# A change to a kernel

A Trainium2 kernel in Tile for eight cores. Each change is traced through the code before it is run; then its result is given, and at the end why.

## The inputs

From the reference program:

~~~python
D_MODEL = 1024
BATCH = 1
SEQ = 1024
DEPTH = 1
CHUNK = 64
W_LRU = D_MODEL
LRU_HEADS = 16
LRU_HEAD_DIM = W_LRU // LRU_HEADS
CONV_WIDTH = 4
LRU_C = 8.0
W_POOL = D_MODEL
POOL_WINDOWS = (2, 4, 8, 16)
POOL_GROUPS = len(POOL_WINDOWS)
POOL_GROUP_DIM = W_POOL // POOL_GROUPS
LN_EPS = 1e-5
DEEPNORM_ALPHA = (2.0 * DEPTH) ** 0.25
DEEPNORM_BETA = (8.0 * DEPTH) ** -0.25
IN_WIDTH = 2 * W_LRU + 2 * W_POOL + 2 * D_MODEL
kernel_name = "hybrid_rglru_multiscale_pool_gated"
~~~

The reference program's inputs, by name, type and shape, before any split over the cores:

~~~text
x: bfloat16 [1, 1024, 1024]
w_in: bfloat16 [1, 1024, 6144]
b_in: bfloat16 [1, 6144]
conv_w: bfloat16 [1, 4, 1024]
conv_b: bfloat16 [1, 1024]
w_rgate: bfloat16 [1, 16, 64, 64]
b_rgate: bfloat16 [1, 1024]
w_igate: bfloat16 [1, 16, 64, 64]
b_igate: bfloat16 [1, 1024]
lru_lambda: bfloat16 [1, 1024]
w_pool: bfloat16 [1, 4, 256, 256]
b_pool: bfloat16 [1, 1024]
pool_scale: bfloat16 [1, 1024]
w_proj_a: bfloat16 [1, 1024, 1024]
w_proj_b: bfloat16 [1, 1024, 1024]
w_out: bfloat16 [1, 1024, 1024]
b_out: bfloat16 [1, 1024]
ln_gain: bfloat16 [1, 1024]
ln_bias: bfloat16 [1, 1024]
~~~

## The kernel

This version passes the check below. Lines that stand in the diff are not repeated here, as marked.

~~~python
import numpy as np
import ml_dtypes
import concourse.bass as bass
from concourse import mybir
from concourse.libnrt import (
    PhysicalAddress, get_dma_mask_from_physical, logical_to_physical_core_id,
)
ALL = ("core_a", "core_b", "hbm")
F32 = mybir.dt.float32
BF = mybir.dt.bfloat16
ACT = mybir.ActivationFunctionType
ALU = mybir.AluOpType
GROUPS = [list(range(8))]
D = 1024
S = 1024
PH = 512
ALPHA = 2.0 ** 0.25
EPS = 1e-5 / (ALPHA * ALPHA)
XA, ZA, XB, ZB, GA, GB = range(6)
def input_shard_spec():
    return {
        "conv_w": (None, None, ALL),
        "conv_b": (None, ALL),
        "w_rgate": (None, ALL, None, None),
        "b_rgate": (None, ALL),
        "w_igate": (None, ALL, None, None),
        "b_igate": (None, ALL),
        "lru_lambda": (None, ALL),
        "w_pool": (None, ("core_a", "core_b"), None, "hbm"),
        "b_pool": (None, ALL),
        "pool_scale": (None, ALL),
    }
def _pool_table():
    table = np.zeros((8, 128, 272), np.float32)
    i = np.arange(128)[:, None]
    for core in range(8):
        win = 2 ** (1 + core // 2)
        j = np.arange(128)[None, :]
        lag = j - i
        inside = (lag >= 0) & (lag < win)
        table[core, :, 0:128] = inside / np.minimum(j + 1.0, win) - (lag == 0)
        table[core, :, 128:256] = inside / win - (lag == 0)
        j2 = np.arange(16)[None, :]
        lag2 = j2 + 128 - i
        table[core, :, 256:272] = ((lag2 >= 0) & (lag2 < win)) / win
    return table.astype(ml_dtypes.bfloat16)
def kernel(tc, ins, outs):
    nc = tc.nc
    out = outs[0]
    x = ins["x"][0]
    w_in = ins["w_in"][0].rearrange("(k p) c -> p k c", p=128)
    PE, AC, VE, SP = (mybir.EngineType.PE, mybir.EngineType.Activation,
                      mybir.EngineType.DVE, mybir.EngineType.SP)
    ptab = nc.inline_tensor(_pool_table(), name="pool_band")
    import contextlib
    with contextlib.ExitStack() as es:
        cst = es.enter_context(tc.sbuf_pool(name="cst", bufs=1))
        wrk = es.enter_context(tc.sbuf_pool(name="wrk", bufs=2))
        ps_t = es.enter_context(tc.psum_pool(name="ps_t", bufs=2))
        ps_m = es.enter_context(tc.psum_pool(name="ps_m", bufs=6))
        def mm_tile(name):
            return ps_m.tile([128, 512], F32, name=name, tag="mm")
        ident = cst.tile([128, 128], BF, name="ident")
        nc.gpsimd.memset(ident[:], 0.0)
        nc.gpsimd.affine_select(
            out=ident[:], in_=ident[:], compare_op=ALU.not_equal, fill=1.0,
            base=0, pattern=[[-1, 128]], channel_multiplier=1,
        )
        wz = cst.tile([128, 512], BF, name="wz")
# ... lines 70 to 76 stand in the diff
        wraw = cst.tile([128, 2, 64], BF, name="wraw")
        band = cst.tile([128, 272], BF, name="band")
# ... lines 79 to 87 stand in the diff
        w_o = cst.tile([128, 8, D], BF, name="w_o")
        def load_x(b):
            nc.sync.dma_start(out=x_nat[:, b], in_=x[b * 128:(b + 1) * 128, :])
        for i, n in enumerate(("conv_b", "b_rgate", "b_igate", "lru_lambda")):
            nc.gpsimd.dma_start(out=small1[i:i + 1, :], in_=ins[n][:, :])
        for gi, n in enumerate(("w_rgate", "w_igate")):
            nc.gpsimd.dma_start(out=wraw[:, gi], in_=ins[n][0].rearrange("h d e -> (h d) e"))
        nc.gpsimd.dma_start(out=small2[0:1, :], in_=ins["b_pool"][:, :])
        nc.gpsimd.dma_start(out=small2[1:2, :], in_=ins["pool_scale"][:, :])
        nc.gpsimd.dma_start(out=bo_row[:], in_=ins["b_out"][:, :])
        pid_a = nc.scalar.partition_id()
        nc.scalar.dma_start(
            out=small[0:6, :],
            in_=ins["b_in"][0].rearrange("(s c) -> s c", s=6)[:, bass.ds(pid_a * 128, 128)],
        )
        nc.scalar.dma_start(
            out=w_sec[XA][:], in_=w_in[:, :, bass.ds(pid_a * 128 + XA * D, 128)])
        nc.scalar.dma_start(
            out=w_xb[:], in_=w_in[:, :, bass.ds((pid_a // 2) * 256 + XB * D, 256)])
        with tc.manual_schedule(engines={SP}):
            load_x(0)
            load_x(1)
            load_x(2)
# ... lines 111 to 160 stand in the diff
        convb, b_r, b_i, lam, b_pl, p_sc = (cv[:, 10 + i:11 + i] for i in range(6))
        h_r, h_i, h_za, h_zb, h_ga, h_gb = (hv[:, i:i + 1] for i in range(6))
        nabs, e1, w1, l1, c1, m1, p4, n4 = (sp[:, i:i + 1] for i in range(8))
        def ftile(name):
            return wrk.tile([128, PH], F32, name=name, tag="f", bufs=10)
        def btile(name):
            return wrk.tile([128, 512], BF, name=name, tag="b", bufs=8)
        def t_mm(b):
            if b in (2, 3):
                pt = ps_m.tile([128, D], BF, name=f"pxt{b}", tag="mm")
            else:
                pt = ps_t.tile([128, D], BF, name=f"pxt{b}", tag="tr")
            for k in range(8):
                nc.tensor.transpose(
# ... lines 175 to 189 stand in the diff
            nc.vector.tensor_copy(cv[:, 10:14], pst[:])
        def consts_lam_a():
            nc.vector.tensor_scalar(m1, lam, -1.0, 0.0, ALU.mult, ALU.max)
            nc.vector.scalar_tensor_tensor(nabs, lam, -1.0, lam, ALU.mult, ALU.min)
            nc.scalar.activation(e1, nabs, ACT.Exp)
            nc.vector.tensor_scalar(w1, e1, 1.0, None, ALU.add)
            nc.scalar.activation(l1, w1, ACT.Ln)
        def consts_lam_b():
            nc.vector.scalar_tensor_tensor(c1, w1, 1.0, e1, ALU.subtract, ALU.subtract)
            nc.vector.reciprocal(rw[:], w1)
            nc.vector.tensor_tensor(c1, c1, rw[:], ALU.mult)
            nc.vector.tensor_tensor(l1, l1, c1, ALU.subtract)
            nc.vector.tensor_tensor(l1, l1, m1, ALU.add)
            nc.vector.tensor_scalar(p4, l1, 4.0, None, ALU.mult)
            nc.vector.tensor_scalar(n4, l1, -4.0, None, ALU.mult)
        def consts_halves():
            for col, srcb in enumerate((b_r, b_i, b_sec[ZA], b_sec[ZB], b_sec[GA], b_sec[GB])):
                nc.vector.tensor_scalar(hv[:, col:col + 1], srcb, 0.5, None, ALU.mult)
        def consts_wg():
            for gi in range(2):
                for h in range(2):
                    blk = slice(h * 64, (h + 1) * 64)
                    nc.gpsimd.tensor_copy(wg[blk, gi, blk], wraw[blk, gi])
        def consts_b():
            pst = ps_t.tile([128, 2], BF, name="pst2", tag="tr")
            nc.tensor.transpose(pst[:], small2[:], ident[0:2, 0:2])
# ... lines 216 to 233 stand in the diff
                nc.tensor.transpose(
                    pt[:, k * 128:(k + 1) * 128], w_xb[:, k, h * 128:(h + 1) * 128], ident[:])
            return pt
        def fold_ev(h, pt):
            (nc.scalar.copy if h else nc.vector.tensor_copy)(wxbT[:, h], pt[:])
        def fold_mm(q):
            pm = mm_tile(f"pwp{q}")
            for k4 in range(4):
                k = q * 4 + k4
                for h in range(2):
                    nc.tensor.matmul(
                        pm[:, k4 * 128:(k4 + 1) * 128],
                        lhsT=wxbT[:, h, k * 128:(k + 1) * 128], rhs=wpool[:, h],
                        start=h == 0, stop=h == 1)
            return pm
        def wp_ev(q, pm):
            nc.vector.tensor_copy(wp[:, q * 4:(q + 1) * 4], pm[:].rearrange("p (k j) -> p k j", k=4))
        def warm(n):
            pm = mm_tile("pwarm")
            for _ in range(n):
# ... lines 254 to 261 stand in the diff
            return send[ph][:, :, kind, :]
        def v8(ap):
            return ap.rearrange("p (s c) -> p s c", s=8)
        def xa_ev(ph, pm):
            lo = 3 + ph * PH
            nc.scalar.activation(xa_pad[:, lo:lo + PH], pm[:], ACT.Identity, bias=b_sec[XA])
        def xb_mm(ph):
            pb = mm_tile(f"pxb{ph}")
# ... lines 270 to 292 stand in the diff
            nc.vector.tensor_scalar(acc[:], xa_pad[:, lo:lo + PH], cv[:, 6:7], convb, ALU.mult, ALU.add)
            for k in range(1, 4):
                nc.vector.scalar_tensor_tensor(
                    xc[:] if k == 3 else acc[:], xa_pad[:, lo + k:lo + PH + k], cv[:, 6 + k:7 + k],
                    acc[:], ALU.mult, ALU.add)
            return xc
        def gates_mm(ph, xc):
            pr = mm_tile(f"pr{ph}")
            nc.tensor.matmul(pr[:], lhsT=wg[:, 0], rhs=xc[:], start=True, stop=True)
            pi = mm_tile(f"pi{ph}")
            nc.tensor.matmul(pi[:], lhsT=wg[:, 1], rhs=xc[:], start=True, stop=True)
            return pr, pi
        def gates_act(pr, pi):
            tr, a, th = (ftile(n) for n in ("tr", "a", "th"))
            ti = btile("ti")
            nc.scalar.activation(tr[:], pr[:], ACT.Tanh, bias=h_r, scale=0.5)
            nc.scalar.activation(a[:], tr[:], ACT.Exp, bias=n4, scale=n4)
            nc.scalar.activation(th[:], tr[:], ACT.Tanh, bias=p4, scale=p4)
            nc.scalar.activation(ti[:], pi[:], ACT.Tanh, bias=h_i, scale=0.5)
            return a, th, ti
        def sq_a(a):
            m2 = ftile("m2")
            nc.vector.tensor_tensor(m2[:], a[:], a[:], ALU.mult)
            return m2
        def m2_u1(m2, th, ti, xc):
            u1 = ftile("u1")
            nc.vector.scalar_tensor_tensor(m2[:], m2[:], 1.0, th[:], ALU.add, ALU.mult)
            nc.vector.scalar_tensor_tensor(u1[:], ti[:], 1.0, xc[:], ALU.add, ALU.mult)
            return u1
        def mult(m2):
            m = ftile("m")
            nc.scalar.activation(m[:], m2[:], ACT.Sqrt)
            return m
        def silu_act(pz, hb):
            tz = ftile("tz")
            nc.scalar.activation(tz[:], pz[:], ACT.Tanh, bias=hb, scale=0.5)
            return tz
        def silu_lin(pz, sec, half):
            z4 = ftile("z4")
            nc.vector.tensor_scalar(z4[:], pz[:], b_sec[sec], half, ALU.add, ALU.mult)
            return z4
        def silu_fin(tz, z4):
            sz = btile("sz")
            nc.vector.scalar_tensor_tensor(sz[:], tz[:], 1.0, z4[:], ALU.add, ALU.mult)
            return sz
        def scan(ph, a, u1, m):
            lo, hi = ph * PH, (ph + 1) * PH
            nc.vector.tensor_tensor(u1[:], u1[:], m[:], ALU.mult)
            nc.vector.tensor_tensor_scan(
                hs[:, lo:hi], a[:], u1[:], 0.0 if ph == 0 else hs[:, lo - 1:lo], ALU.mult, ALU.add)
        def out_a(ph, sz):
            lo, hi = ph * PH, (ph + 1) * PH
            nc.vector.tensor_tensor(sv(ph, 0), v8(hs[:, lo:hi]), v8(sz[:]), ALU.mult)
        def out_b(ph, yp, sz):
            nc.vector.tensor_tensor(sv(ph, 1), v8(yp[:]), v8(sz[:]), ALU.mult)
        def pool_mm(ph):
            py = mm_tile(f"py{ph}")
            for t in range(4):
                g = ph * 4 + t
                rhs = band[:, 0:128] if g == 0 else band[:, 128:256]
                nc.tensor.matmul(py[:, t * 128:(t + 1) * 128], lhsT=XBt[:, g], rhs=rhs,
                                 start=True, stop=g == 0, skip_group_check=True)
                if g:
                    nc.tensor.matmul(py[:, t * 128:t * 128 + 16], lhsT=XBt[:, g - 1],
                                     rhs=band[:, 256:272], start=False, stop=True,
                                     skip_group_check=True)
            return py
        def pool_ev(py):
            yp = btile("yp")
            nc.vector.tensor_scalar(yp[:], py[:], b_pl, p_sc, ALU.add, ALU.mult)
            return yp
        def mg_act(pg, hb):
            tg = ftile("tg")
            nc.scalar.activation(tg[:], pg[:], ACT.Tanh, bias=hb, scale=0.5)
            return tg
        def mg_fin(ph, kind, tg):
            nc.vector.tensor_scalar(sv(ph, kind), v8(tg[:]), 0.5 / ALPHA, 0.5 / ALPHA, ALU.mult, ALU.add)
        def exchange(ph):
            with tc.collective(replica_groups=GROUPS, shared_outs=[recv[ph][:]], sems=1) as cc:
                o = recv[ph][:].rearrange("p r k c -> p r (k c)")
                i = send[ph][:].rearrange("p s k c -> p s (k c)")
                inc = cc.remote_dma_broadcast_einops(
                    o, i, remote_sem=cc.sems[0], rearrange="R p S f -> S p R f")
                cc.wait_inc(cc.sems[0], inc, acquire=[recv[ph][:]])
        def proj_out(ph, nm, w, kind, pm, d0, d1):
            for d in range(d0, d1):
                for r in range(8):
                    nc.tensor.matmul(
                        pm[:, d * 64:(d + 1) * 64],
                        lhsT=w[:, r, d * 128:(d + 1) * 128], rhs=recv[ph][:, r, kind],
                        start=r == 0, stop=r == 7)
        def gate_mul(ph, kind, pm, t, d0, d1):
            ds = slice(d0, d1)
            nc.vector.tensor_tensor(
                t[:, ds], pm[:].rearrange("p (d c) -> p d c", d=8)[:, ds],
                recv[ph][:, ds, 2 + kind], ALU.mult)
        def mg_tile(name):
            return wrk.tile([128, 8, 64], BF, name=name)
# ... lines 391 to 525 stand in the diff
            pxa = proj_in(1, XA)
            xa_ev(1, pxa)
            xc = conv_dve(1)
            pg = proj_in(0, GB)
            tg = mg_act(pg, h_gb)
            mg_fin(0, 3, tg)
            consts_out()
            exchange(0)
            pb = xb_mm(1)
            xb_ev(1, pb)
            pr, pi = gates_mm(1, xc)
            a, th, ti = gates_act(pr, pi)
            m2 = sq_a(a)
            pz = proj_in(1, ZA)
            u1 = m2_u1(m2, th, ti, xc)
            m = mult(m2)
            z4 = silu_lin(pz, ZA, 0.25)
            tz = silu_act(pz, h_za)
            py = pool_mm(1)
            yp = pool_ev(py)
            scan(1, a, u1, m)
            sz = silu_fin(tz, z4)
            out_a(1, sz)
            pzb = proj_in(1, ZB)
            tzb = silu_act(pzb, h_zb)
            zb2 = silu_lin(pzb, ZB, 0.5)
            szb = silu_fin(tzb, zb2)
            out_b(1, yp, szb)
            pg = proj_in(1, GA)
            tg = mg_act(pg, h_ga)
            mg_fin(1, 2, tg)
            pg = proj_in(1, GB)
            tg = mg_act(pg, h_gb)
            mg_fin(1, 3, tg)
# ... lines 560 to 567 stand in the diff
                pm = mm_tile("ppb0")
                proj_out(0, "b", w_pb, 1, pm, 0, 8)
                gate_mul(0, 1, pm, mb0, 0, 8)
                mg_add(mg0, ma0, mb0, 0, 8)
# ... lines 572 to 602 stand in the diff
~~~

## The check

Each version is built for the chip and then run in the instruction-level simulator with its race detector on. The run must end, and the outputs must be finite and agree with the reference within bounds. A version can fail by a data race, a semaphore race, a deadlock, NaN or inf, wrong values, a read of memory that it has not written, or a refusal by the build. The simulator fills memory that was never written with NaN and refuses most reads of bytes that still belong to an earlier tile. Tile gives a tile its slot at its first write; tiles of one tag take their slots in the order in which the code first writes them, while other ready work may be reordered; a deadlock over slots is found when the kernel is built. The race detector takes semaphore waits and drains, with what follows from them, as order. Queue order serves between TensorE's matmuls and transposes, except in the row-tile case below; on another engine it does not order a compute instruction's write after an earlier compute instruction's read, whatever the distance. It also counts as data races, when nothing orders them, two engines on one PSUM bank and 32-partition quadrant, reads included; two matmuls from different row tiles of one tiling mode into one bank and quadrant; and two Pool instructions in which different Q7 cores both read or both write the same 16 partitions, the cores being counted from each operand's start partition. A wait on an engine's compute instruction covers its earlier compute instructions. Most reads of SBUF or PSUM bytes last written under another tensor's name are refused, padding included.

## Change 1, to the kernel above

~~~diff
--- before.py
+++ after.py
@@ -70,7 +70,7 @@
         nc.vector.memset(wz[:], 0.0)
         wz_o = cst.tile([128, 1], F32, name="wz_o")
         nc.scalar.activation(wz_o[:], wz[:, 0:1], ACT.Tanh)
-        x_nat = cst.tile([128, 8, D], BF, name="x_nat")
+        x_nat = cst.tile([128, 4, D], BF, name="x_nat")
         small = cst.tile([10, 128], BF, name="small")
         small1 = cst.tile([4, 128], BF, name="small1")
         small2 = cst.tile([2, 128], BF, name="small2")
@@ -79,9 +79,11 @@
         wpool = cst.tile([128, 2, 128], BF, name="wpool")
         w_xb = cst.tile([128, 8, 256], BF, name="w_xb")
         w_sec = {s: cst.tile([128, 8, 128], BF, name=f"w_sec{s}") for s in (XA, ZA, ZB, GA, GB)}
-        x_row = cst.tile([128, D], BF, name="x_row")
-        gain = cst.tile([128, 512], BF, name="gain")
-        lbias = cst.tile([128, 512], BF, name="lbias")
+        xr = [cst.tile([128, D], BF, name=f"xr{p}") for p in range(2)]
+        gain = cst.tile([128, 256], BF, name="gain")
+        lbias = cst.tile([128, 256], BF, name="lbias")
+        for p in (1, 0):
+            nc.vector.memset(xr[p][64:128, :], 0.0)
         bo_row = cst.tile([1, D], BF, name="bo_row")
         w_pa = cst.tile([128, 8, D], BF, name="w_pa")
         w_pb = cst.tile([128, 8, D], BF, name="w_pb")
@@ -111,50 +113,47 @@
             load_x(3)
             nc.sync.dma_start(out=small[6:10, :], in_=ins["conv_w"][0])
             pid_s = nc.sync.partition_id()
+            def load_row(ph):
+                nc.sync.dma_start(out=xr[ph][0:64, :], in_=x[bass.ds(pid_s * 64 + ph * PH, 64), :])
+            load_row(1)
             nc.sync.dma_start(
                 out=wpool[:], in_=ins["w_pool"][0, 0].rearrange("(h c) j -> c h j", h=2))
             nc.sync.dma_start(out=band[:], in_=ptab[bass.ds(pid_s, 1)].rearrange("o p f -> (o p) f"))
-            for sec in (ZA, ZB, GA):
+            for sec in (ZA, ZB, GA, GB):
                 nc.sync.dma_start(
                     out=w_sec[sec][:], in_=w_in[:, :, bass.ds(pid_s * 128 + sec * D, 128)])
-            for b in range(4, 8):
-                load_x(b)
-            nc.sync.dma_start(
-                out=w_sec[GB][:], in_=w_in[:, :, bass.ds(pid_s * 128 + GB * D, 128)])
-            srcs = {}
+            load_row(0)
             for t, n in ((w_pa, "w_proj_a"), (w_pb, "w_proj_b"), (w_o, "w_out")):
                 src = ins[n][0].rearrange("(k p) c -> p k c", p=128)
                 for k in range(0, 8, 4):
                     nc.sync.dma_start(out=t[:, k:k + 4], in_=src[:, k:k + 4])
-            for ph in range(2):
-                nc.sync.dma_start(
-                    out=x_row[ph * 64:(ph + 1) * 64, :],
-                    in_=x[bass.ds(pid_s * 64 + ph * PH, 64), :])
             for t, n in ((gain, "ln_gain"), (lbias, "ln_bias")):
-                for h in range(2):
+                for q in range(4):
                     nc.sync.dma_start(
-                        out=t[h * 64:(h + 1) * 64, :],
-                        in_=ins[n][:, h * 512:(h + 1) * 512].to_broadcast([64, 512]))
+                        out=t[q * 32:(q + 1) * 32, :],
+                        in_=ins[n][:, q * 256:(q + 1) * 256].to_broadcast([32, 256]))
         wg = cst.tile([128, 2, 128], BF, name="wg")
         cv = cst.tile([128, 16], F32, name="cv")
         hv = cst.tile([128, 8], F32, name="hv")
         sp = cst.tile([128, 8], F32, name="sp")
         rw = cst.tile([128, 1], F32, name="rw")
-        diag = cst.tile([128, 4, 128], BF, name="diag")
         wxbT = cst.tile([128, 2, D], BF, name="wxbT")
         wp = cst.tile([128, 8, 128], BF, name="wp")
-        bo = cst.tile([128, D], BF, name="bo")
         bo_f = cst.tile([1, D], F32, name="bo_f")
-        ones = cst.tile([128, 64], BF, name="ones")
-        swap = cst.tile([128, 128], F32, name="swap")
-        xT = [cst.tile([128, 8, PH], BF, name=f"xT{p}") for p in range(2)]
+        bo_h = cst.tile([1, D], BF, name="bo_h")
+        bsel = cst.tile([128, 64], BF, name="bsel")
+        shifts = cst.tile([128, 256], F32, name="shifts")
+        eps = cst.tile([128, 1], F32, name="eps")
+        xT = cst.tile([128, 8, PH], BF, name="xT")
+        xts = cst.tile([128, 8, 64], BF, name="xts")
+        xg = cst.tile([128, 8, 512], BF, name="xg")
         xa_pad = cst.tile([128, 3 + S], BF, name="xa_pad")
         XBt = cst.tile([128, 8, 128], BF, name="XBt")
         hs = cst.tile([128, S], F32, name="hs")
         send = [cst.tile([128, 8, 4, 64], BF, name=f"send{p}") for p in range(2)]
         recv = [cst.tile([128, 8, 4, 64], BF, name=f"recv{p}") for p in range(2)]
-        fin = [cst.tile([128, 512], BF, name=f"fin{p}") for p in range(2)]
-        allout = [cst.tile([128, 8, 512], BF, name=f"allout{p}") for p in range(2)]
+        fin = [[cst.tile([128, 256], BF, name=f"fin{p}{c}") for c in range(2)] for p in range(2)]
+        allout = [[cst.tile([128, 8, 256], BF, name=f"allout{p}{c}") for c in range(2)] for p in range(2)]
         nc.gpsimd.memset(wg[:], 0.0)
         nc.vector.memset(xa_pad[:, 0:3], 0.0)
         b_sec = {s: cv[:, s:s + 1] for s in range(6)}
@@ -175,15 +174,31 @@
                     pt[:, k * 128:(k + 1) * 128], x_nat[:, b, k * 128:(k + 1) * 128], ident[:])
             return pt
         def t_ev(b, pt, eng):
-            dst = xT[b // 4][:, :, (b % 4) * 128:(b % 4 + 1) * 128]
+            dst = xT[:, :, b * 128:(b + 1) * 128]
             srcv = pt[:].rearrange("p (k s) -> p k s", k=8)
             (nc.vector.tensor_copy if eng == "v" else nc.scalar.copy)(dst, srcv)
+        def row_t():
+            pt = ps_t.tile([128, 512], BF, name="pxr", tag="tr")
+            for k in range(8):
+                nc.tensor.transpose(
+                    pt[:, k * 64:(k + 1) * 64], xr[1][0:64, k * 128:(k + 1) * 128], ident[0:64, 0:64])
+            nc.vector.tensor_copy(xts[:].rearrange("p k c -> p (k c)"), pt[:])
+        def row_gather():
+            with tc.collective(replica_groups=GROUPS, shared_outs=[xg[:]], sems=1) as cc:
+                inc = cc.remote_dma_broadcast_einops(
+                    xg[:], xts[:].rearrange("p k c -> p (k c)"), remote_sem=cc.sems[0],
+                    repeat="R p f -> S p R f")
+                cc.wait_inc(cc.sems[0], inc, acquire=[xg[:]])
+        def rhs_x(ph, k):
+            return xT[:, k] if ph == 0 else xg[:, :, k * 64:(k + 1) * 64]
+        def lhs_x(ph, k, t):
+            if ph == 0:
+                return xT[:, k, t * 128:(t + 1) * 128]
+            return xg[:, 2 * t:2 * t + 2, k * 64:(k + 1) * 64]
         def consts_a():
             pst = ps_t.tile([128, 10], BF, name="pst", tag="tr")
             nc.tensor.transpose(pst[:], small[:], ident[0:10, 0:10])
             nc.vector.tensor_copy(cv[:, 0:10], pst[:])
-            for k in range(4):
-                nc.vector.tensor_scalar(diag[:, k], ident[:], cv[:, 6 + k:7 + k], None, ALU.mult)
         def consts_a2():
             pst = ps_t.tile([128, 4], BF, name="pst1", tag="tr")
             nc.tensor.transpose(pst[:], small1[:], ident[0:4, 0:4])
@@ -216,18 +231,24 @@
             nc.vector.tensor_copy(cv[:, 14:16], pst[:])
         def consts_out():
             nc.gpsimd.tensor_scalar(bo_f[:], bo_row[:], 1.0 / ALPHA, None, ALU.mult)
-            nc.gpsimd.tensor_copy(bo[0:1, :], bo_f[:])
-            nc.gpsimd.tensor_tensor(bo[32:33, :], bo_f[:], bo[0:1, :], ALU.subtract)
-        nc.gpsimd.memset(bo[:], 0.0)
-        nc.gpsimd.memset(ones[:], 0.0)
-        nc.gpsimd.memset(ones[0:1, :], 1.0)
-        nc.gpsimd.memset(ones[32:33, :], 1.0)
-        nc.gpsimd.memset(swap[:], 0.0)
-        for base in (-64, 64):
-            nc.gpsimd.affine_select(
-                out=swap[:], in_=swap[:], compare_op=ALU.not_equal, fill=1.0,
-                base=base, pattern=[[-1, 128]], channel_multiplier=1,
-            )
+            nc.gpsimd.tensor_copy(bo_h[:], bo_f[:])
+            nc.gpsimd.tensor_tensor(bo_f[:], bo_f[:], bo_h[:], ALU.subtract)
+            for p in range(2):
+                nc.gpsimd.tensor_copy(xr[p][64:65, :], bo_h[:])
+                nc.gpsimd.tensor_copy(xr[p][96:97, :], bo_f[:])
+        def consts_sel():
+            nc.gpsimd.tensor_copy(bsel[:], ident[:, 0:64])
+            nc.gpsimd.memset(bsel[64:65, :], 1.0)
+            nc.gpsimd.memset(bsel[96:97, :], 1.0)
+            nc.gpsimd.memset(eps[:], EPS)
+            nc.gpsimd.memset(shifts[:], 0.0)
+            for base in (0, 128):
+                nc.gpsimd.affine_select(
+                    out=shifts[:], in_=shifts[:], compare_op=ALU.not_equal, fill=1.0,
+                    base=base, pattern=[[-1, 256]], channel_multiplier=1)
+            for p in range(2):
+                for c in range(2):
+                    nc.gpsimd.memset(allout[p][c][:], 0.0)
         def fold_t(h):
             pt = ps_t.tile([128, D], BF, name=f"pwt{h}", tag="tr")
             for k in range(8):
@@ -254,8 +275,9 @@
                 nc.tensor.matmul(pm[:], lhsT=wz[:, 0:128], rhs=wz[:], start=True, stop=True)
         def proj_in(ph, sec):
             pm = mm_tile(f"p{ph}s{sec}")
+            o = pm[:] if ph == 0 else pm[:].rearrange("p (r c) -> p r c", r=8)
             for k in range(8):
-                nc.tensor.matmul(pm[:], lhsT=w_sec[sec][:, k], rhs=xT[ph][:, k],
+                nc.tensor.matmul(o, lhsT=w_sec[sec][:, k], rhs=rhs_x(ph, k),
                                  start=k == 0, stop=k == 7)
             return pm
         def sv(ph, kind):
@@ -270,23 +292,12 @@
             for t in range(4):
                 for k in range(8):
                     nc.tensor.matmul(
-                        pb[:, t * 128:(t + 1) * 128], lhsT=xT[ph][:, k, t * 128:(t + 1) * 128],
+                        pb[:, t * 128:(t + 1) * 128], lhsT=lhs_x(ph, k, t),
                         rhs=wp[:, k], start=k == 0, stop=k == 7)
             return pb
         def xb_ev(ph, pb):
             nc.vector.tensor_copy(
                 XBt[:, ph * 4:ph * 4 + 4], pb[:].rearrange("p (t j) -> p t j", t=4))
-        def conv(ph):
-            lo = ph * PH
-            pc = mm_tile(f"pc{ph}")
-            for k in range(4):
-                nc.tensor.matmul(pc[:], lhsT=diag[:, k], rhs=xa_pad[:, lo + k:lo + PH + k],
-                                 start=k == 0, stop=k == 3)
-            return pc
-        def conv_ev(pc):
-            xc = btile("xc")
-            nc.scalar.activation(xc[:], pc[:], ACT.Identity, bias=convb)
-            return xc
         def conv_dve(ph):
             lo = ph * PH
             acc, xc = ftile("cacc"), btile("xc")
@@ -391,135 +402,109 @@
         def mg_add(mg, ma, mb, d0, d1):
             ds = slice(d0, d1)
             nc.vector.tensor_tensor(mg[:, ds], ma[:, ds], mb[:, ds], ALU.add)
-        def out_base(ph):
-            po = [mm_tile(f"po{ph}{c}") for c in range(2)]
-            for c in range(2):
-                for h in range(2):
-                    e = h * 512 + c * 256
+        def out_base(ph, c):
+            po = mm_tile(f"po{ph}{c}")
+            for q in range(4):
+                nc.tensor.matmul(
+                    po[q * 32:(q + 1) * 32, 0:256], lhsT=bsel[:, c * 32:(c + 1) * 32],
+                    rhs=xr[ph][:, q * 256:(q + 1) * 256], start=True, stop=False)
+            return po
+        def out_mm(po, mg, c):
+            for d in range(8):
+                for q in range(4):
                     nc.tensor.matmul(
-                        po[c][h * 64:(h + 1) * 64, 0:256], lhsT=ident[:, ph * 64:(ph + 1) * 64],
-                        rhs=x_row[:, e:e + 256], start=True, stop=False)
-                for h in range(2):
-                    e = h * 512 + c * 256
-                    nc.tensor.matmul(po[c][h * 64:(h + 1) * 64, 0:256], lhsT=ones[:],
-                                     rhs=bo[:, e:e + 256], start=False, stop=False)
-            return po
-        def out_mm(po, mg, c, d0, d1):
-            for d in range(d0, d1):
-                for h in range(2):
-                    e = h * 512 + c * 256
-                    nc.tensor.matmul(
-                        po[c][h * 64:(h + 1) * 64, 0:256], lhsT=mg[:, d],
-                        rhs=w_o[:, d, e:e + 256], start=False, stop=d == 7)
-        def ln_stats(st, po, c):
-            nc.vector.bn_stats(st[:, c], po[c][:, 0:256])
-        def ln_aggr(st):
+                        po[q * 32:(q + 1) * 32, 0:256], lhsT=mg[:, d, c * 32:(c + 1) * 32],
+                        rhs=w_o[:, d, q * 256:(q + 1) * 256], start=False, stop=d == 7)
+        def ln_stats(po):
+            st = wrk.tile([128, 6], F32, name="st")
+            nc.vector.bn_stats(st[:], po[:, 0:256])
+            return st
+        def ln_share(st):
+            pw = ps_t.tile([128, 24], F32, name="pw", tag="tr")
+            for j in range(4):
+                nc.tensor.matmul(pw[:, j * 6:(j + 1) * 6], lhsT=shifts[:, 128 - 32 * j:256 - 32 * j],
+                                 rhs=st[:], start=True, stop=True)
+            return pw
+        def ln_center(po, pw):
             mv = wrk.tile([128, 2], F32, name="mv")
-            nc.vector.bn_aggr(mv[:], st[:].rearrange("p a b -> p (a b)"))
-            return mv
-        def ln_swap(mv):
-            pw = ps_t.tile([128, 2], F32, name="pw", tag="tr")
-            nc.tensor.matmul(pw[:], lhsT=swap[:], rhs=mv[:], start=True, stop=True)
-            return pw
-        def ln_norm(ph, po, mv, pw):
-            q = wrk.tile([128, 8], F32, name="q")
-            dd, ss, nm, vv, rs, nb = (q[:, i:i + 1] for i in range(6))
-            nc.vector.tensor_tensor(dd, mv[:, 0:1], pw[:, 0:1], ALU.subtract)
-            nc.vector.tensor_scalar(ss, mv[:, 1:2], pw[:, 1:2], 0.5, ALU.add, ALU.mult)
-            nc.vector.scalar_tensor_tensor(vv, dd, 0.25, dd, ALU.mult, ALU.mult)
-            nc.vector.tensor_scalar(nm, mv[:, 0:1], pw[:, 0:1], 0.5, ALU.add, ALU.mult)
-            nc.vector.scalar_tensor_tensor(vv, ss, EPS, vv, ALU.add, ALU.add)
-            nc.vector.reciprocal(rs, vv)
-            nc.scalar.activation(rs, rs, ACT.Sqrt)
+            nc.vector.bn_aggr(mv[:], pw[:])
+            sd = wrk.tile([128, 1], F32, name="sd")
+            nc.scalar.activation(sd[:], mv[:, 1:2], ACT.Sqrt, bias=eps[:])
             t = wrk.tile([128, 256], F32, name="lnt")
-            t2 = wrk.tile([128, 256], BF, name="lnt2")
-            lo, hi = slice(0, 256), slice(256, 512)
-            nc.vector.scalar_tensor_tensor(t[:], po[0][:, 0:256], nm, gain[:, lo], ALU.subtract, ALU.mult)
-            nc.vector.scalar_tensor_tensor(nb, nm, -1.0, rs, ALU.mult, ALU.mult)
-            nc.scalar.activation(t2[:], po[1][:, 0:256], ACT.Identity, bias=nb, scale=rs)
-            nc.vector.scalar_tensor_tensor(fin[ph][:, lo], t[:], rs, lbias[:, lo], ALU.mult, ALU.add)
-            nc.vector.tensor_tensor(t2[:], t2[:], gain[:, hi], ALU.mult)
-            nc.vector.tensor_tensor(fin[ph][:, hi], t2[:], lbias[:, hi], ALU.add)
-        def gather(cc, ph):
-            for c in range(2):
-                cols = slice(c * 256, (c + 1) * 256)
-                sem = cc.sems[ph * 2 + c]
-                for arm in tc.SwitchCoreId([mybir.EngineType.Pool], n=128):
-                    rank = arm.logical % 8
-                    base = arm.logical - rank
-                    root = logical_to_physical_core_id(base)
-                    pa = PhysicalAddress.from_phys(root)
-                    masks = [get_dma_mask_from_physical(logical_to_physical_core_id(base + r), root)
-                             for r in range(8)]
-                    cc.remote_dma(
-                        allout[ph][:, rank, cols], fin[ph][:, cols], remote_sem=sem,
-                        pid=pa.pnc, routing_id=pa.rid, dma_engine_mask=masks[rank])
-                    if rank == 0:
-                        cc.wait_inc(sem, sum(bin(m).count("1") for m in masks),
-                                    acquire=[allout[ph][:, :, cols]])
-                o = out[0, ph * PH:(ph + 1) * PH, :].rearrange("(r p) (h f) -> h p r f", r=8, h=2)
-                for h in range(2):
-                    nc.sync.dma_start(out=o[h][:, :, cols], in_=allout[ph][h * 64:(h + 1) * 64, :, cols],
-                                      cond=pid_s == 0)
+            nc.vector.scalar_tensor_tensor(t[:], po[:, 0:256], mv[:, 0:1], gain[:], ALU.subtract, ALU.mult)
+            return sd, t
+        def ln_final(ph, c, sd, t):
+            nc.vector.reciprocal(sd[:], sd[:])
+            nc.vector.scalar_tensor_tensor(fin[ph][c][:], t[:], sd[:], lbias[:], ALU.mult, ALU.add)
+        def gather(cc, ph, c):
+            sem = cc.sems[ph * 2 + c]
+            for arm in tc.SwitchCoreId([mybir.EngineType.Pool], n=128):
+                rank = arm.logical % 8
+                base = arm.logical - rank
+                root = logical_to_physical_core_id(base)
+                pa = PhysicalAddress.from_phys(root)
+                masks = [get_dma_mask_from_physical(logical_to_physical_core_id(base + r), root)
+                         for r in range(8)]
+                cc.remote_dma(
+                    allout[ph][c][:, rank], fin[ph][c][:], remote_sem=sem,
+                    pid=pa.pnc, routing_id=pa.rid, dma_engine_mask=masks[rank])
+                if rank == 0:
+                    cc.wait_inc(sem, sum(bin(m).count("1") for m in masks), acquire=[allout[ph][c][:]])
+            o = out[0, ph * PH:(ph + 1) * PH, :].rearrange(
+                "(r t p) (q f) -> t q p r f", r=8, t=2, q=4)[c]
+            for q in range(4):
+                nc.sync.dma_start(out=o[q], in_=allout[ph][c][q * 32:(q + 1) * 32])
         with tc.manual_schedule(engines={PE, AC, VE}):
             warm(5)
             t0 = t_mm(0)
             t_ev(0, t0, "a")
-            warm(1)
             t1 = t_mm(1)
             t_ev(1, t1, "v")
             t2 = t_mm(2)
             t_ev(2, t2, "a")
             t3 = t_mm(3)
             t_ev(3, t3, "v")
-            warm(1)
             consts_a()
             pxa = proj_in(0, XA)
             xa_ev(0, pxa)
+            row_t()
+            row_gather()
             f0 = fold_t(0)
             fold_ev(0, f0)
             f1 = fold_t(1)
             fold_ev(1, f1)
             consts_a2()
-            pc = conv(0)
-            xc = conv_ev(pc)
+            xc = conv_dve(0)
+            consts_wg()
+            consts_sel()
+            pz = proj_in(0, ZA)
             consts_lam_a()
+            consts_halves()
+            z4 = silu_lin(pz, ZA, 0.25)
+            tz = silu_act(pz, h_za)
             wp0 = fold_mm(0)
             wp_ev(0, wp0)
             wp1 = fold_mm(1)
             wp_ev(1, wp1)
-            consts_halves()
             consts_lam_b()
-            consts_wg()
             pr, pi = gates_mm(0, xc)
             a, th, ti = gates_act(pr, pi)
+            pzb = proj_in(0, ZB)
+            consts_b()
+            m2 = sq_a(a)
+            zb2 = silu_lin(pzb, ZB, 0.5)
+            u1 = m2_u1(m2, th, ti, xc)
+            tzb = silu_act(pzb, h_zb)
+            m = mult(m2)
             pb = xb_mm(0)
             xb_ev(0, pb)
-            m2 = sq_a(a)
-            u1 = m2_u1(m2, th, ti, xc)
-            m = mult(m2)
-            consts_b()
-            pz = proj_in(0, ZA)
-            tz = silu_act(pz, h_za)
-            z4 = silu_lin(pz, ZA, 0.25)
             py = pool_mm(0)
+            sz = silu_fin(tz, z4)
+            szb = silu_fin(tzb, zb2)
             yp = pool_ev(py)
-            t4 = t_mm(4)
-            t5 = t_mm(5)
-            t_ev(4, t4, "a")
-            t_ev(5, t5, "v")
-            pzb = proj_in(0, ZB)
+            out_b(0, yp, szb)
             scan(0, a, u1, m)
-            sz = silu_fin(tz, z4)
             out_a(0, sz)
-            tzb = silu_act(pzb, h_zb)
-            zb2 = silu_lin(pzb, ZB, 0.5)
-            t6 = t_mm(6)
-            t7 = t_mm(7)
-            t_ev(6, t6, "a")
-            t_ev(7, t7, "v")
-            szb = silu_fin(tzb, zb2)
-            out_b(0, yp, szb)
             pg = proj_in(0, GA)
             tg = mg_act(pg, h_ga)
             mg_fin(0, 2, tg)
@@ -560,8 +545,10 @@
             exchange(1)
             ma0, mb0, mg0 = mg_tile("ma"), mg_tile("mb"), mg_tile("mg")
             ma1, mb1, mg1 = mg_tile("ma"), mg_tile("mb"), mg_tile("mg")
-            with tc.collective(replica_groups=GROUPS, shared_outs=[allout[0][:], allout[1][:]],
-                               sems=4) as cc:
+            with tc.collective(
+                replica_groups=GROUPS,
+                shared_outs=[allout[p][c][:] for p in range(2) for c in range(2)], sems=4,
+            ) as cc:
                 pm = mm_tile("ppa0")
                 proj_out(0, "a", w_pa, 0, pm, 0, 8)
                 gate_mul(0, 0, pm, ma0, 0, 8)
@@ -572,31 +559,37 @@
                 pm = mm_tile("ppa1")
                 proj_out(1, "a", w_pa, 0, pm, 0, 8)
                 gate_mul(1, 0, pm, ma1, 0, 8)
-                po0 = out_base(0)
-                out_mm(po0, mg0, 0, 0, 8)
-                st0 = wrk.tile([128, 2, 6], F32, name="st")
-                ln_stats(st0, po0, 0)
-                out_mm(po0, mg0, 1, 0, 8)
-                ln_stats(st0, po0, 1)
-                mv0 = ln_aggr(st0)
+                po = [out_base(0, c) for c in range(2)]
+                out_mm(po[0], mg0, 0)
+                st_a = ln_stats(po[0])
+                out_mm(po[1], mg0, 1)
+                pw_a = ln_share(st_a)
+                sd_a, t_a = ln_center(po[0], pw_a)
+                st_b = ln_stats(po[1])
+                ln_final(0, 0, sd_a, t_a)
+                gather(cc, 0, 0)
                 pm = mm_tile("ppb1x")
                 proj_out(1, "b", w_pb, 1, pm, 0, 4)
-                pw0 = ln_swap(mv0)
+                pw_b = ln_share(st_b)
+                sd_b, t_b = ln_center(po[1], pw_b)
                 gate_mul(1, 1, pm, mb1, 0, 4)
-                ln_norm(0, po0, mv0, pw0)
-                gather(cc, 0)
+                ln_final(0, 1, sd_b, t_b)
+                gather(cc, 0, 1)
                 mg_add(mg1, ma1, mb1, 0, 4)
                 pm = mm_tile("ppb1y")
                 proj_out(1, "b", w_pb, 1, pm, 4, 8)
                 gate_mul(1, 1, pm, mb1, 4, 8)
                 mg_add(mg1, ma1, mb1, 4, 8)
-                po1 = out_base(1)
-                st1 = wrk.tile([128, 2, 6], F32, name="st")
-                out_mm(po1, mg1, 0, 0, 8)
-                ln_stats(st1, po1, 0)
-                out_mm(po1, mg1, 1, 0, 8)
-                ln_stats(st1, po1, 1)
-                mv1 = ln_aggr(st1)
-                pw1 = ln_swap(mv1)
-                ln_norm(1, po1, mv1, pw1)
-                gather(cc, 1)
+                po = [out_base(1, c) for c in range(2)]
+                out_mm(po[0], mg1, 0)
+                st_a = ln_stats(po[0])
+                out_mm(po[1], mg1, 1)
+                pw_a = ln_share(st_a)
+                sd_a, t_a = ln_center(po[0], pw_a)
+                st_b = ln_stats(po[1])
+                ln_final(1, 0, sd_a, t_a)
+                gather(cc, 1, 0)
+                pw_b = ln_share(st_b)
+                sd_b, t_b = ln_center(po[1], pw_b)
+                ln_final(1, 1, sd_b, t_b)
+                gather(cc, 1, 1)
~~~

### Trace

1. The diff in order, without judgement:
- `x_nat` goes to 4 blocks.
- `x_row` becomes `xr[0..1]`, with a Vector memset of rows 64:128. `gain` and `lbias` become 256 wide.
- Sync loads: `load_row(1)` comes early, `load_row(0)` later, and `gain`/`lbias` load in four 32-partition bands.
- `diag`, `bo`, `ones` and `swap` go. `bo_h`, `bsel`, `shifts`, `eps`, `xts` and `xg` come. `xT` becomes one tile, and `fin`/`allout` are split by `c`.
- `row_t`, `row_gather`, `rhs_x`, `lhs_x` and `consts_sel` are new. `consts_out` writes rows 64 and 96 of `xr`.
- The PE convolution goes. `out_base`/`out_mm` use 32-partition quarters. LayerNorm statistics pass through `shifts`.
- `gather` runs per `(ph, c)`, and the output DMA loses `cond=pid_s == 0`.
- The order of phase 0 and of the tail changes.

2. Space. `x_nat` and `xT` each give back 8 KiB per partition; `xg` takes 8 KiB, `xts` 1 KiB, the second row tile 2 KiB and `bo_h` 2 KiB. `diag`, `bo`, `gain` and `lbias` give back 4 KiB, and `shifts` costs 512 B more than `swap`. The net is a saving, so space closes.

3. Does any read reach `x_nat` beyond block 3? The loads are 0 to 3 and `t_mm` is called with 0 to 3; the calls for 4 to 7 are removed. `t_ev` with b=3 writes columns 384:512 of `xT`, whose width is 512. Closed.

4. `row_t`. `xr[1][0:64, k*128:(k+1)*128]` is [64,128], its identity is `ident[0:64, 0:64]`, and the output is [128,64] at `k*64`. For k=0, 3 and 7 the columns are 0:64, 192:256 and 448:512 of a 512-wide BF tile. Even 64-element runs suit the paired writes of a 2-byte transpose that the Trainium skill's PSUM page describes. All eight use the same input rows, so no two row tiles meet in the bank. Rows 0:64 come from `load_row(1)`; the memset touches only 64:128.

5. `row_gather`. `xts` flattens to [128,512], and "R p f -> S p R f" gives every receiver [128,8,512], the shape of `xg`. So `xg[p,R,k*64+c]` is x at row 512+R*64+c, feature k*128+p. `rhs_x(1,k)` is [128,8,64], and the output is viewed as "p (r c)", so column r*64+c is the right token. `lhs_x(1,k,t)` takes ranks 2t and 2t+1, 128 tokens in order; t=3 takes ranks 6 and 7. The two-dimensional stationary operand fits the operand pattern of several step/count pairs; no printed line refuses it. The arrival wait carries `acquire=[xg[:]]`, so the PE readers follow it.

6. Can the gather block Pool in a cycle? It needs only the transposes and one Vector copy, both ahead of any use of `wg`. Pool work behind it, such as `consts_wg`, waits for peers that need nothing from that work. No cycle.

7. PSUM slots, tag "mm", 6 buffers: pwarm, pxt2, pxt3, p0 XA, p0 ZA, pwp0; then pwp1 takes pwarm's, pr pxt2's, pi pxt3's, ZB's XA's, pxb0 ZA's and py0 pwp0's. Each old tile's readers (`t_ev`, `xa_ev`, `silu_lin`, `silu_act`, `wp_ev`) stand ahead on their queues. Tag "tr": pst waits for t0's copy, pxr for t1's, pwt0 for pst's, pwt1 for pxr's, pst1 for pwt0's and pst2 for pwt1's. All of these copies come earlier. Closed.

8. The "f" tag has 10 buffers: cacc, z4, tz, tr, a, th, m2, second z4, u1, tzb. The eleventh, m, finds cacc finished, since `conv_dve(0)` is well ahead on Vector. The next, tg, needs one finished tile; tr and th are finished by then. Scalar runs `tzb`, then `mult`; Vector runs `sq_a`, `zb2`, `m2_u1`. `mult` needs `m2_u1`, which needs no later Scalar result. No deadlock.

9. Phase-0 constants. `conv_dve(0)` uses `convb` after `consts_a2`; `silu_act(pz, h_za)` follows `consts_halves`; `gates_act` uses n4 and p4 after `consts_lam_b`; `pool_ev` uses columns 14:16 after `consts_b`. Each writer comes first.

10. `out_base`. `bsel` is `ident[:, 0:64]`, so rows 0:64 select tokens and rows 64 up are zero, except 64 and 96, set to 1. `xr` holds x in rows 0:64, the high and low bias parts in 64 and 96, and zero elsewhere. For c=1, columns 32:64 select tokens 32 to 63. Every contracted row has a writer. Are Pool's one-row writes after whole-tile writes by other Q7 cores unordered? In `bsel` they overlap in the same tile, so the tracked write-after-write dependency puts a semaphore wait between them.

11. Accumulation. `start=True` for q=0..3 clears the bank's bits over 32 partitions each, the zero region on the PSUM page of the Trainium skill. The four groups lie in separate quadrants, so none clears another. `out_mm` then adds d=0..7 and stops at 7. All contract 128 rows, so only column tiles differ.

12. Statistics. `shifts` has ones at column k and at k+128. For j=0, columns 128:256 give the identity; for j=1, columns 96:224 give source row m-32 modulo 128; for j=3, m-96 modulo 128. Each lane thus gets the four quarters' six numbers of its token, 24 columns, for `bn_aggr`. The `pw` groups start and stop singly. Then (po-mean)*gain, 1/sqrt(var+eps) and lbias follow, with `gain` banded by q to match `po`. `scalar_tensor_tensor` has one PSUM tensor input, which is legal.

13. Output order. "(r t p) (q f) -> t q p r f" indexed by c makes token r*64+c*32+p, and `allout[q*32:(q+1)*32]` is [32,8,256]. This agrees with `mg[:, d, c*32:(c+1)*32]`.

14. The lost `cond`. Seven cores now also store `allout` to `out`. Are those bytes unwritten? `consts_sel` sets all four `allout` tiles to 0.0 under the same names, so the values are finite. On the root, peers' writes are declared through `shared_outs`, and `wait_inc` acquires the tile before the store. Would the other cores' zeros spoil the result? Formerly those cores wrote nothing to `out`, so only the root's copy can have been compared if each core owns its own; a shared `out` would be spoilt. The printed lines declare no sharing of `out`.

15. Gather semaphores: `ph * 2 + c` gives 0 to 3 with `sems=4`, one use each. Tail tiles `st`, `mv`, `sd` and `lnt` have two buffers, and each third first-write follows the first tile's last reader. Closed.

16. Weighing: no certain fault was found. The riskiest new access is the unconditional store of `allout` on non-root cores, closed by `nc.gpsimd.memset(allout[p][c][:], 0.0)` as far as printed lines reach. Next are the `repeat` broadcast and the two-part stationary operand. The forecast is a pass.

Verdict before the run: it passes the check (chance of passing: 75 in 100).

### Result

The version was refused by the build.

~~~text
AssertionError: matmul: the stationary operand (lhsT) lowers to [[4096, 128], [512, 2], [1, 64]], which must be a [K, M] pattern with exactly one free dimension (got 3 dims including the partition dim); slice or rearrange lhsT so its free dims merge (the compiler back end: "RHS AP can only have one free dimension")
~~~

## Trying a fix

The message refuses a stationary operand of three dimensions, [[4096, 128], [512, 2], [1, 64]]. The 4096 is the row of `xg`, 8 × 512 elements. The [512, 2] is the step over two ranks in `xg[:, 2 * t:2 * t + 2, k * 64:(k + 1) * 64]`, and [1, 64] is one rank's tokens. Between those two runs lie the other features' columns, so the free dims cannot merge. Change 1 added this return in `lhs_x`, used by `xb_mm(1)`; step 5 let it through. A repair must give each matmul one rank's 64 contiguous columns and still place 128 tokens down the partitions. Splitting in `xb_mm` does so without another tile or another gather layout. The other printed stationary operands have one free dimension; `rhs_x(1, k)` is a moving operand.

~~~diff
--- before.py
+++ after.py
@@ -195,5 +195,5 @@
             if ph == 0:
                 return xT[:, k, t * 128:(t + 1) * 128]
-            return xg[:, 2 * t:2 * t + 2, k * 64:(k + 1) * 64]
+            return xg[:, t, k * 64:(k + 1) * 64]
         def consts_a():
             pst = ps_t.tile([128, 10], BF, name="pst", tag="tr")
@@ -290,9 +290,13 @@
         def xb_mm(ph):
             pb = mm_tile(f"pxb{ph}")
+            n = 1 if ph == 0 else 2
+            m = 128 // n
             for t in range(4):
-                for k in range(8):
-                    nc.tensor.matmul(
-                        pb[:, t * 128:(t + 1) * 128], lhsT=lhs_x(ph, k, t),
-                        rhs=wp[:, k], start=k == 0, stop=k == 7)
+                for h in range(n):
+                    for k in range(8):
+                        nc.tensor.matmul(
+                            pb[h * m:(h + 1) * m, t * 128:(t + 1) * 128],
+                            lhsT=lhs_x(ph, k, t * n + h),
+                            rhs=wp[:, k], start=k == 0, stop=k == 7)
             return pb
         def xb_ev(ph, pb):
~~~

Every phase-1 operand becomes [[4096, 128], [1, 64]]. Rank 2t fills partitions 0:64 and rank 2t+1 fills 64:128, so token order stays. Each group of eight ends before the next starts, and the halves lie in different quadrants, so no start clears an open sum. All contract 128 rows; no tile is added. The remaining risk is a fault in the tail or in the unconditional output store, which the build had not reached. A pass is more likely than not. Chance of passing: 72 in 100.

The patched version passed the check.

The run confirms that one-rank stationary operands build and that the whole version, tail and unconditional output store included, passes; it was not run on a chip. "Every phase-1 operand becomes [[4096, 128], [1, 64]]" holds only for `lhsT` in `xb_mm(1)`: the moving `rhs_x(1, k)` keeps two free dimensions. The patch cures the fault, giving up only the single 128-token matmul per `t` and `k`. That a repair "must give each matmul one rank's 64 contiguous columns" is stricter than the rule: a copy of `xg` into a tile whose tokens are contiguous would also leave one free dimension in a 128-token operand. That repair was not run.

## Why change 1 failed

The deciding rule comes from the message: a stationary operand is `[K, M]` with exactly one free dimension. The limit is on `lhsT`; `rhs_x(1, k)` has two free dimensions as the moving operand and stays in the version that passes. Before the change `xb_mm` read `xT[ph][:, k, t * 128:(t + 1) * 128]`, one run of 128 tokens in both phases, so the rule was never touched.

On a chip. The build refuses this version, so no program exists and nothing reaches a chip.

The trace in hindsight. Step 5 went wrong. It met the exact operand, "`lhs_x(1,k,t)` takes ranks 2t and 2t+1", and closed it with "The two-dimensional stationary operand fits the operand pattern of several step/count pairs; no printed line refuses it." The general access-pattern form was taken as permission for a stationary operand, and the absence of a printed refusal as proof.

Stationary operands of the passing kernel, such as `wxbT[:, h, k * 128:(k + 1) * 128]` or `w[:, r, d * 128:(d + 1) * 128]`, have one free run, so none of them was a precedent for two. Step 16 named the operand as a risk but ranked it third.

Step 6 is right that there is no cycle, but wrong in so far as it has Pool work wait for the peers' arrivals. `cc.wait_inc(cc.sems[0], inc, acquire=[xg[:]])` executes nothing on Pool by default; this core's later accesses to `xg` wait for the count. That had no part in the refusal.

Step 14 left open whether the zeros stored by the other cores could spoil a shared `out`. The patched version keeps that store and passes, so the check does not object to it.

To carry over. When a matmul's `lhsT` is redirected to a buffer with another layout, write out its steps and counts: the free dimensions must merge into one, even where the same split is accepted as `rhs`.
